# A change to a kernel

A Trainium2 kernel in raw Bass. Each change is traced through the code before it is run; then its result is given, and at the end why.

## The inputs

From the reference program:

~~~python
D_MODEL = 1024
BATCH = 1
SEQ = 512
DEPTH = 1
GRID_W = 64
HEAD_DIM = 64
A_HEADS = D_MODEL // (2 * HEAD_DIM)
A_KV_HEADS = A_HEADS // 4
A_WINDOW = 128
A_BLOCK = 128
B_HEADS = D_MODEL // (2 * HEAD_DIM)
B_KH_MAX = 8
B_KW = 16
D_FF = 4 * D_MODEL
EPS = 1e-6
A_WIDTH = A_HEADS * HEAD_DIM
A_KV_WIDTH = A_KV_HEADS * HEAD_DIM
B_WIDTH = B_HEADS * HEAD_DIM
IN_WIDTH = A_WIDTH + 2 * A_KV_WIDTH + 3 * B_WIDTH + 2 * D_MODEL
DEPTH_2 = 2
N_Q_HEADS = 8
N_KV_HEADS = 2
GQA_GROUP = N_Q_HEADS // N_KV_HEADS
ATTN_WIDTH = N_Q_HEADS * HEAD_DIM
KV_WIDTH = N_KV_HEADS * HEAD_DIM
N_CONV_GROUPS = 8
CONV_WIDTH = N_CONV_GROUPS * HEAD_DIM
MIX_WIDTH = ATTN_WIDTH + CONV_WIDTH
CONV_K = 3
WINDOW = 128
BLOCK = 128
D_FF_2 = 2816
NORM_EPS = 1e-6
Q_END = ATTN_WIDTH
K_END = Q_END + KV_WIDTH
V_END = K_END + KV_WIDTH
CB_END = V_END + CONV_WIDTH
CC_END = CB_END + CONV_WIDTH
CH_END = CC_END + CONV_WIDTH
IN_WIDTH_2 = CH_END
_drawn_inputs = setup_inputs
def setup_inputs(seed=0):
    out = dict(first_inputs(seed))
    for name, value in second_inputs(seed + 1).items():
        if name != "x":
            out[name + "_2"] = value
    return out
def setup_inputs(seed=0):
    import zlib
    import numpy as np
    out = dict(_drawn_inputs(seed))
    spreads = {}
    factors = {'norm_mix': 5.75,
     'b_gate': 21.407,
     'sink': 8.0,
     'rpb': 4.143,
     'attn_sink_2': 3.43,
     'norm_mlp': 6.297}
    for name, (base, spread) in spreads.items():
        noise = np.random.default_rng([zlib.crc32(name.encode()), seed]).standard_normal(out[name].shape)
        drawn = base * np.exp(spread * noise) if base else spread * noise
        out[name] = __import__('jax').numpy.asarray(drawn.astype(out[name].dtype))
    for name, factor in factors.items():
        out[name] = (out[name] * factor).astype(out[name].dtype)
    return out
~~~

## The kernel

This version passes the check below. Parts that the changes do not touch are left out, as marked.

~~~python
from contextlib import ExitStack
from dataclasses import dataclass
import numpy as np
from concourse import mybir
F32 = mybir.dt.float32
F32R = mybir.dt.float32r
ALU = mybir.AluOpType
ACT = mybir.ActivationFunctionType
AX_X = mybir.AxisListType.X
P = 128
TOKENS = 512
D_MODEL = 1024
HEAD = 64
HEADS = 8
KV_HEADS = 2
GROUP = HEADS // KV_HEADS
BLOCK = 128
BLOCKS = TOKENS // BLOCK
KT = D_MODEL // P
FF_CHUNK = 8
FF_RING = FF_CHUNK + 2
FF1_TILES = 4096 // P
FF2_TILES = 2816 // P
LAYERS_2 = 2
EPS = 1e-6
SCALE = HEAD ** -0.5
MASKED = 1e30
UNIT = KT * P
UNITS_HELD = 3
Z_RING = 5
WARMING = 11
GRID_W = 64
GRID_R = TOKENS // GRID_W
WIN_W = 16
BLOCK_C = BLOCK // GRID_R
SPAN_C = 2 * BLOCK_C
REL_C = 31
REL_PAD = (BLOCK_C - 1 + SPAN_C) * GRID_R
REL_ROWS = GRID_R * HEADS
FINAL = 8
HALF_BLOCK = BLOCK // 2
WINDOW_1 = [(max(0, i - 1) * BLOCK, (min(BLOCKS, i + 2) - max(0, i - 1)) * BLOCK) for i in range(BLOCKS)]
WINDOW_2 = [(max(0, i - 1) * BLOCK, (i + 1 - max(0, i - 1)) * BLOCK) for i in range(BLOCKS)]
WINDOW_B = [(0, BLOCK + HALF_BLOCK)] + [(i * BLOCK - HALF_BLOCK, 2 * BLOCK) for i in (1, 2)] + \
           [((BLOCKS - 1) * BLOCK - HALF_BLOCK, BLOCK + HALF_BLOCK)]
CHUNKS_V = [(j * BLOCK, BLOCK) for j in range(BLOCKS)]
CHUNKS_VB = [(0, HALF_BLOCK)] + [(j * BLOCK - HALF_BLOCK, BLOCK) for j in range(1, BLOCKS)] + \
            [(TOKENS - HALF_BLOCK, HALF_BLOCK)]
def whole_chunks(windows):
    return [[(s // BLOCK + c, c * BLOCK, BLOCK) for c in range(n // BLOCK)] for s, n in windows]
KEYS = {"a": WINDOW_1, "b": WINDOW_B, "c0": WINDOW_2, "c1": WINDOW_2}
CHUNKS = {"a": whole_chunks(WINDOW_1), "c0": whole_chunks(WINDOW_2), "c1": whole_chunks(WINDOW_2),
          "b": [[(i, 0, CHUNKS_VB[i][1]), (i + 1, CHUNKS_VB[i][1], CHUNKS_VB[i + 1][1])] for i in range(BLOCKS)]}
SINK = {"a": 0, "b": None, "c0": 1, "c1": 2}
EXP_SCALE = {"a": SCALE, "b": 1.0, "c0": SCALE, "c1": SCALE}
BUFFERS = {"a": 1, "b": 1, "c0": 2, "c1": 2}
MIX_NORM = {"a": 0, "c0": 3, "c1": 6}
GAIN = {0: 0, 1: 1, 3: 4, 4: 5, 5: 6, 6: 7, 7: 8}
class Signal:
    def __init__(self, handle, step=1):
        self.s, self.step, self.value, self.at = handle, step, 0, {}
    def will(self, key):
        assert key not in self.at, key
        self.value += self.step
        self.at[key] = self.value
    def __getitem__(self, key):
        return self.at[key]
class Once:
    def __init__(self, engine):
        self.e, self.had = engine, {}
    def wait_ge(self, semaphore, value):
        if value > self.had.get(semaphore.name, 0):
            self.had[semaphore.name] = value
            self.e.wait_ge(semaphore, value)
@dataclass
class Result:
    unit: int
    k_tiles: int
    columns: int
    source: tuple
    bank: int
    bank_before: int | None
    x_before: int | None = None
class Plan:
    SIGNALS = {
        "fetch": (), "split_first": ("first_hi", "first_lo"), "split_v": ("w_hi", "w_lo_v"), "split_g": ("w_hi", "w_lo_g"), "k_step": (), "k_last": (),
        "h_tile": ("h_hi", "h_lo"), "gain_product": ("gain_product",),
        "square_first": ("squared",), "square_zero": ("squared", "square_sum"), "square": ("squared", "square_sum"), "square_last": ("squared",),
        "scaled_first": ("scaled_squared",), "scaled": ("scaled_squared", "scaled_sum"),
        "norm": ("norm_summed", "rooted", "rms_inv"),
        "norm_twice": ("norm_summed", "scaled_summed", "mean_part", "mean_mixed", "rooted", "rms_inv"),
        "norm_first": ("first_rooted", "rms_first"), "rescale": ("rescaled",),
        "stack": ("stacked_hi",), "stack_lo": ("stacked_lo",), "v_evac": (), "v_turn": ("turned", "v_copied"),
        "project": ("project_hi",), "project_lo": ("project_lo",),
        "gate": ("gated",), "merge_a": (), "merge_b": ("merged", "mg_hi", "mg_lo"), "residual": (),
        "relu": ("positive_squared", "act_hi", "act_lo"), "silu": ("silued",), "product": ("product", "act_hi", "act_lo"),
        "conv_c": (), "conv_h": ("conv_u",), "conv_own": ("conv_own",), "conv_earlier": ("conv_back_1", "conv_back_2"),
        "conv_b": ("conv_out",), "conv_hi": ("project_hi",), "conv_lo": ("project_lo",), "pad_conv": ("conv_padded",),
        "score": ("scored", "biased"), "mask_bias": ("bias_half", "bias_masked"), "softmax": ("row_max", "sink_max", "neg_max", "sink_shift"),
        "exps": ("exped",), "turn": ("turned", "turn_copied"), "multiply": ("multiplied",),
        "normalise": ("row_total", "row_inv", "normalised"), "turn_out": ("turned", "y_hi"), "y_lo": ("y_lo",),
        "sinks_8": ("sinks_8",), "rel_bias": ("rel_spread",), "dist_2": (),
        "warm_root": (), "output": ("norm_summed", "rooted", "inverted"),
    }
    OF_SINKS = ("sink_max", "sink_shift", "row_total")
    def __init__(self, signals, units):
        self.sig, self.units, self.jobs = signals, units, []
        self.results, self.z_uses, self.banks = [], [], {}
        self.split_job, self.lo_by, self.unit_result = "split_v", {}, {}
        self.hidden, self.hidden_until = {}, []
        self.turns, self.values, self.scores, self.groups, self.chunks = [], [], [], {}, {}
        self.slot, self.beside = 0, []
        self.current, self.ready_results, self.pending_norm = 0, [], None
        self.h_last, self.x_result, self.phase_result = {}, {}, {}
    def add(self, job, key=(), r=None, z=None):
        self.jobs.append((job, key, r, z))
        for name in self.SIGNALS[job]:
            if name not in self.OF_SINKS or SINK[key[0]] is not None:
                self.sig[name].will(key)
        if r is not None and job not in ("k_step", "k_last"):
            self.sig["evacuated"].will(r)
    def value(self, name, key):
        return self.sig[name].s, self.sig[name].at[key]
    def later(self, slots, job, *key):
        self.beside.append((self.slot + slots, job, key))
        self.beside.sort(key=lambda step: step[0])
    def next_slot(self):
        while self.beside and self.beside[0][0] <= self.slot:
            self.run(*self.beside.pop(0)[1:])
        self.slot += 1
    def finish_beside(self):
        while self.beside:
            self.run(*self.beside.pop(0)[1:])
# ... lines 134 to 140 left out
        if job in ("turn", "turn_out", "v_turn"):
# ... lines 142 to 149 left out
            self.chunks.setdefault(BUFFERS[key[0]], []).append(key)
        self.add(job, key)
        if job == "score" and key[3] == GROUP - 1:
            name, i, g, _ = key
            if name == "b" and i in (0, 2):
                self.add("mask_bias", (i + 1, g))
            self.add("softmax", (name, i, g))
            self.later(2, "exps", name, i, g)
        elif job == "multiply" and key[2:] == (1, len(CHUNKS[key[0]][key[1]]) - 1):
            self.add("normalise", key[:2])
        elif job == "turn_out":
            self.later(1, "y_lo", *key)
        elif job == "conv_hi":
            self.later(2, "conv_lo", *key)
    def z(self, name, key):
        self.z_uses.append((name, key))
        return len(self.z_uses) - 1
    def z_free(self, j):
        name, key = self.z_uses[j - Z_RING]
        return self.value(name, key)
    def split(self, u):
        self.lo_by[u] = "w_lo_g" if self.split_job == "split_g" else "w_lo_v"
        self.add(self.split_job, u)
    def next_unit(self, r, slots=1):
        u = self.current
        self.unit_result[u] = r
        self.current += 1
        if u + UNITS_HELD < len(self.units):
            self.add("fetch", u + UNITS_HELD)
            self.later(slots, "split", u + UNITS_HELD)
    def result(self, unit, k_tiles, columns, source, bank=None):
        r = len(self.results)
        if bank is None:
            bank = (r if r < UNITS_HELD else r - 1) % 3
        self.results.append(Result(unit, k_tiles, columns, source, bank, self.banks.get(bank)))
        self.banks[bank] = r
        return r
    def steps(self, r, ks, slots=True):
        for k in ks:
            last = k == self.results[r].k_tiles - 1
            self.add("k_last" if last else "k_step", k, r)
            if last:
                self.sig["mm_done"].will(r)
            elif slots:
                self.next_slot()
    def dense(self, k_tiles, columns, source, closes_unit=True, bank=None):
        r = self.result(self.current, k_tiles, columns, source, bank)
        self.steps(r, range(k_tiles))
        if closes_unit:
            self.next_unit(r)
        self.next_slot()
        return r
    def dense_pair(self, k_tiles, source):
        pair = [self.result(self.current + n, k_tiles, 0, source) for n in range(2)]
        for r in pair:
            self.steps(r, range(k_tiles - 1))
        for r in pair:
            self.steps(r, [k_tiles - 1])
            self.next_unit(r, 0)
            self.next_slot()
        return pair
    def dense_h(self, s):
        if self.ready_results:
            return self.ready_results.pop(0)
        r = self.dense(KT, 0, ("h", s))
        self.h_last[s] = r
        if self.pending_norm is not None:
            self.norm(self.pending_norm)
            self.pending_norm = None
        return r
    def dense_first(self):
        results = [self.result(u, KT, 0, ("h", 0)) for u in range(UNITS_HELD)]
        for k in range(KT):
            self.add("h_tile", (0, k))
            self.add("split_first", k)
        for k in range(KT):
            self.square(0, k)
# ... lines 227 to 238 left out
    def norm(self, s):
        if s != 2:
            self.values.append(("rooted", s))
            self.add("norm", s, None, self.z("rms_inv", s))
            return
        self.values.append(("first_rooted", ()))
        self.turns.append(("norm_twice", s))
        self.add("norm_twice", s, None, (self.z("rooted", s), self.z("rms_inv", s)))
        self.later(12, "norm_first")
        for m in range(KT):
            self.later(16 + 4 * m, "rescale", m)
    def square(self, s, m):
        if m == 0:
            self.add("square_first", (s, m))
        else:
            self.add("square" if s > 0 else "square_zero", (s, m), None, self.z("square_sum", (s, m)))
    def norm_tile(self, s, m):
        self.add("h_tile", (s, m))
        self.square(s, m)
        if s == 2:
            if m == 0:
                self.add("scaled_first", (s, m))
            else:
                self.add("scaled", (s, m), None, self.z("scaled_sum", (s, m)))
    def output_norm_tile(self, m):
        if m < KT - 1:
            self.square(FINAL, m)
        else:
            self.add("square_last", (FINAL, m), None, self.z("norm_summed", FINAL))
        if m == KT - 2:
            self.add("warm_root")
    def stack(self, s, what):
        r = self.dense_h(s)
        self.add("stack", (s, what), r, self.z("stacked_lo", (s, what)))
        self.later(2, "stack_lo", s, what)
    def project_v(self, s, t, first):
        r = self.dense_h(s)
        starts = range(0, len(CHUNKS_V if t is None else CHUNKS_VB), 4)
        self.add("v_evac", (s, t), r, self.z("turned", (s, t, starts[-1])))
        for n, c in enumerate(starts):
            self.later(first + 2 * n, "v_turn", s, t, c)
    def project(self, s, what, t):
        r = self.dense_h(s)
        self.add("project", (what, t), r, self.z("project_lo", (what, t)))
        self.later(2, "project_lo", what, t)
    def qkv_gqa(self, s, after_v):
        self.stack(s, "k")
        self.project_v(s, None, after_v)
        for t in range(4):
            self.stack(s, t)
    def attend(self, name, first, period, delay):
        for i in range(BLOCKS):
            chunks = range(len(CHUNKS[name][i]))
            for g in range(2):
                at = first + period * (2 * i + g)
                for n in range(GROUP):
                    self.later(at + n, "score", name, i, g, n)
                for c in chunks:
                    self.later(at + delay + 2 * c, "turn", name, i, g, c)
                for c in chunks:
                    self.later(at + delay + 3 + 2 * c, "multiply", name, i, g, c)
            self.later(at + delay + 2 * len(chunks) + 5, "turn_out", name, i)
    def out_projection(self, source, s):
        for m in range(KT):
            self.residual(m, self.dense(KT, 0, source))
            self.norm_tile(s, m)
    def residual(self, m, r):
        self.add("residual", m, r)
        self.results[r].x_before = self.x_result.get(m)
        self.x_result[m] = r
# ... lines 309 to 313 left out
        self.split_job = "split_g"
# ... lines 315 to 332 left out
        self.split_job = "split_v"
# ... lines 334 to 350 left out
        self.split_job = "split_g"
# ... lines 352 to 363 left out
        self.split_job = "split_v"
# ... lines 365 to 387 left out
    def hidden_tile(self, s, t):
        key, place = (s, t), len(self.hidden)
        self.hidden[key] = place
        r = self.dense_h(s)
        if s == 1:
            self.add("relu", key, r, (self.z("positive_squared", key), self.z("act_lo", key)))
            return
        silu = self.z("silued", key), self.z("product", key)
        self.add("silu", key, r, silu)
        r = self.dense_h(s)
        self.add("product", key, r, (silu[1], self.z("act_lo", key)))
    def hidden_free(self, key):
        s, t = key
        place = self.hidden[key]
        return self.phase_result[s] if t < FF_RING else self.hidden_until[place - FF_RING]
# ... lines 403 to 415 left out
def half(n):
    return slice(HEAD * n, HEAD * n + HEAD)
def block(i):
    return slice(i * BLOCK, (i + 1) * BLOCK)
def by_column(ap):
    return ap.rearrange("p (r c) -> p c r", r=GRID_R)
def column_major(ap):
    return ap.rearrange("p (c r) -> p c r", r=GRID_R)
def place(name, h):
    return h if name == "b" else 2 * (h % GROUP) + h // GROUP
def value_head(name, h):
    return h if name == "b" else h // GROUP
def two_blocks(nc, dram, out):
    stack = ExitStack()
    with stack:
        def sbuf(name, shape, dt=F32, on=stack):
            return on.enter_context(nc.sbuf_tensor(name, shape, dt))
        def signal(name, step=1):
            return Signal(stack.enter_context(nc.semaphore(name)), step)
# ... lines 435 to 458 left out
        all_hi = sbuf("w_hi", [P, UNITS_HELD, UNIT], F32R)
        all_lo = sbuf("w_lo", [P, UNITS_HELD, UNIT], F32R)
        w_raw, w_hi, w_lo = ([t[:, i, :] for i in range(UNITS_HELD)] for t in (all_raw, all_hi, all_lo))
        scaled_sum = sbuf("scaled_sum", [P, TOKENS])
        rms_inv = sbuf("rms_inv", [P, TOKENS])
# ... lines 464 to 496 left out
            v2 = sbuf("v2", [P, BLOCKS, KV_HEADS, HEAD], F32, on)
            probs_t2 = sbuf("probs_t2", [P, 2, TOKENS], F32, on)
            out_q2 = sbuf("out_q2", [P, TOKENS], F32, on)
            probs_2 = sbuf("probs_2", [P, 3, GROUP, 2 * BLOCK], F32, on)
            cv_hi = sbuf("cv_hi", [P, 4, TOKENS], F32R, on)
            cv_lo = sbuf("cv_lo", [P, 4, TOKENS], F32R, on)
            conv_c = sbuf("conv_c", [P, TOKENS], F32, on)
            conv_y = sbuf("conv_y", [P, TOKENS], F32, on)
            conv_u = sbuf("conv_u", [P, TOKENS + 2], F32, on)
            dist_2 = sbuf("dist_2", [P, 2 * BLOCK], F32, on)
        bank = [stack.enter_context(nc.psum_tensor(f"bank{i}", [P, TOKENS], F32)) for i in range(8)]
        dense_bank, score_bank, turn_bank, value_bank = bank[0:4], bank[3:5], bank[5:7], bank[7]
        names = dict.fromkeys(name for of in Plan.SIGNALS.values() for name in of)
        signals = {name: signal(name) for name in [*names, "mm_done", "evacuated", "ones_set", "eps_set", "rel_cleared", "spread", "rms_spread", "output_done"]}
        landed = [signal(f"w_landed{i}", 16) for i in range(UNITS_HELD)]
        first_landed = [signal(f"first_landed{q}", 16) for q in range(KT)]
        x_landed = [signal(f"x_landed{m}", 16) for m in range(KT)]
        x_back = [signal(f"x_back{m}", 16) for m in range(KT)]
        in_landed = {name: signal(f"{name}_landed", 16) for name in
                     ("gains", "identity", "dist_1", "sinks", "gate_bias", "conv_w", "dist_2", "rel", "bias")}
        signals["rel_kept"] = signal("rel_kept", 16)
        out_stored = signal("out_stored", 16)
        units = plan_units(dram)
        plan = Plan(signals, units)
        jobs = plan.all()
        done = plan.value
        signals["rel_kept"].will(())
        queries = {"a": qa, "c0": q2, "c1": q2}
        keys_hi = {"a": ka_hi, "c0": k2_hi, "c1": k2_hi}
        keys_lo = {"a": ka_lo, "c0": k2_lo, "c1": k2_lo}
        values = {"a": va, "b": vb, "c0": v2, "c1": v2}
        probs_of = {1: probs_1, 2: probs_2}
        turned_of = {1: probs_t1, 2: probs_t2}
        out_q_of = {1: out_q1, 2: out_q2}
        y_hi_of = {"a": qa[:, 0:4, :], "b": qb_hi[:, :, :], "c0": q2[:, 0:4, :], "c1": q2[:, 0:4, :]}
        y_lo_of = {"a": qa[:, 4:8, :], "b": qb_lo[:, :, :], "c0": q2[:, 4:8, :], "c1": q2[:, 4:8, :]}
        name_of = {0: "a", 3: "c0", 6: "c1"}
        def operand(source, k):
            if source[0] == "h":
                return h_hi[:, k, :], h_lo[:, k, :], ("h_lo", (source[1], k))
            if source[0] == "y":
                return y_hi_of[source[1]][:, k, :], y_lo_of[source[1]][:, k, :], ("y_lo", (source[1], BLOCKS - 1))
            if source[0] == "mg":
# ... lines 540 to 548 left out
        def product_pairs(name, h):
            if name == "b":
                t, at = h // 2, half(h % 2)
                return [(qs[at, t, :], ks[at, t, :]) for qs, ks in ((qb_hi, kb_hi), (qb_hi, kb_lo), (qb_lo, kb_hi))]
            kv = h // GROUP
            return [(queries[name][:, h, :], keys_hi[name][:, kv, :]), (queries[name][:, h, :], keys_lo[name][:, kv, :])]
        def scores_need(name, h):
            return ("project_lo", ("qb", h // 2)) if name == "b" else ("stacked_lo", (MIX_NORM[name], h % GROUP))
        def values_need(name):
            return ("v_copied", (0, 3, 4)) if name == "b" else ("v_copied", (MIX_NORM[name], None, 0))
# ... lines 559 to 563 left out
        def turn_freed(n):
            job, key = plan.turns[n]
            if job == "norm_twice":
                return done("mean_mixed", key)
            return done({"v_turn": "v_copied", "turn": "turn_copied", "turn_out": "y_lo"}[job], key)
        def score_free(n):
            if n < 2:
                return done("evacuated", UNITS_HELD)
            return done("biased", plan.scores[n - 2])
        def stats(t, i, g):
            return t[:, i % 2, 4 * g:4 * g + 4]
        def by_place(t, name, i, g):
            first, step = place(name, 4 * g), place(name, 4 * g + 1) - place(name, 4 * g)
            return t[:, i % 2, first:first + 3 * step + 1:step]
        def x_is(s, m):
            if s == 0:
                return x_landed[m].s, 16
            return done("evacuated", x_of[s, m])
        x_of = {}
        for job, key, r, _ in jobs:
# ... lines 584 to 587 left out
        def stack_copies(s, what):
            name = name_of[s]
            q, k_hi, k_lo = queries[name], keys_hi[name], keys_lo[name]
            if what == "k":
                return ([(kv, k_hi[half(to), kv, :]) for kv in range(KV_HEADS) for to in range(2)],
                        [(kv, k_hi[half(kv), kv, :], k_lo[half(to), kv, :]) for kv in range(KV_HEADS) for to in range(2)])
            tile = [q[:, what, :], q[:, GROUP + what, :]]
            return ([(n, tile[n][half(n), :]) for n in range(2)],
                    [(n, tile[n][half(n), :], tile[n][half(1 - n), :]) for n in range(2)])
        def project_parts(key):
            what, t = key
            if what == "qb":
                return qb_hi[:, t, :], qb_lo[:, t, :]
            if what == "kb":
                return kb_hi[:, t, :], kb_lo[:, t, :]
            return cv_hi[:, t, :], cv_lo[:, t, :]
        def first_part(q):
            return slice(P * q, P * q + P)
        def gate_buffer(n):
            return (gates_a if n < KT else gates_b)[:, n % 2, :]
        def h_gain(s, m):
            return gain_product[:, m:m + 1] if s == 2 else gains[:, GAIN[s], m:m + 1]
        def tensor_program(engine):
# ... lines 611 to 614 left out
            for job, key, r, zs in jobs:
                if job in ("k_step", "k_last"):
# ... lines 617 to 619 left out
                    if u < UNITS_HELD:
                        pe.wait_ge(*done("first_lo", k))
                    if k == 0:
                        if u >= UNITS_HELD:
                            pe.wait_ge(*done(plan.lo_by[u], u))
                        if result.bank_before is not None:
                            pe.wait_ge(*done("evacuated", result.bank_before))
# ... lines 627 to 719 left out
        for job, key, r, zs in jobs:
            if job == "v_evac":
                v_result[key], v_buffer[key] = r, zs
        def scalar_program(engine):
            act = Once(engine)
            act.wait_ge(signals["eps_set"].s, 1)
            engine.activation(root_ready[:, :], eps_col[:, :], ACT.Copy)
            def buffer(j):
                if j >= Z_RING:
                    act.wait_ge(*plan.z_free(j))
                return z[j % Z_RING][:, :]
            def square(key, to, m, event, scale=1.0):
                act.wait_ge(*x_is(*key))
                engine.activation(to, x[:, m, :], ACT.Square, scale=scale).then_inc(event.s, 1)
            for job, key, r, zs in jobs:
                if job == "split_first":
                    act.wait_ge(first_landed[key].s, 16)
                    engine.activation(all_hi[:, :, first_part(key)], all_raw[:, :, first_part(key)], ACT.Copy).then_inc(signals["first_hi"].s, 1)
                elif job in ("split_v", "split_g"):
                    u = key
                    s, width = u % UNITS_HELD, units[u][1]
                    act.wait_ge(landed[s].s, 16 * (u // UNITS_HELD))
                    act.wait_ge(*done("mm_done", plan.unit_result[u - UNITS_HELD]))
                    engine.activation(w_hi[s][:, 0:width], w_raw[s][:, 0:width], ACT.Copy).then_inc(signals["w_hi"].s, 1)
                elif job == "h_tile":
                    s, m = key
                    act.wait_ge(*x_is(s, m))
                    act.wait_ge(in_landed["gains"].s, 16)
                    if s > 0:
                        act.wait_ge(*done("mm_done", h_until[s]))
                    if s == 2:
                        act.wait_ge(*done("gain_product", ()))
                    engine.activation(h_hi[:, m, :], x[:, m, :], ACT.Copy, scale=h_gain(s, m)).then_inc(signals["h_hi"].s, 1)
                elif job == "square_first":
                    s, m = key
                    if s > 0:
                        act.wait_ge(*done("norm_summed", s - 1))
                    square(key, square_sum[:, :], m, signals["squared"])
                elif job in ("square", "square_zero", "square_last"):
                    square(key, buffer(zs), key[1], signals["squared"])
                elif job == "scaled_first":
                    square(key, scaled_sum[:, :], key[1], signals["scaled_squared"], gains[:, 2, key[1]:key[1] + 1])
                elif job == "scaled":
                    square(key, buffer(zs), key[1], signals["scaled_squared"], gains[:, 2, key[1]:key[1] + 1])
                elif job == "norm":
                    act.wait_ge(*done("norm_summed", key))
                    act.wait_ge(signals["eps_set"].s, 1)
                    engine.activation(buffer(zs), value_bank[:, :], ACT.Sqrt, bias=eps_col[:, :], scale=1 / D_MODEL).then_inc(signals["rooted"].s, 1)
                elif job == "norm_twice":
                    act.wait_ge(*done("mean_mixed", key))
                    engine.activation(buffer(zs[1]), z[zs[0] % Z_RING][:, :], ACT.Sqrt, bias=0.0, scale=1.0).then_inc(signals["rooted"].s, 1)
                elif job == "norm_first":
                    engine.activation(buffer(zs), value_bank[:, :], ACT.Sqrt, bias=eps_col[:, :], scale=1 / D_MODEL).then_inc(signals["first_rooted"].s, 1)
                elif job == "stack":
                    act.wait_ge(*done("evacuated", r))
                    copies, _ = stack_copies(*key)
                    for n, hi in copies:
                        copy = engine.activation(hi, z[zs % Z_RING][half(n), :], ACT.Copy)
                    copy.then_inc(signals["stacked_hi"].s, 1)
                elif job == "v_turn":
# ... lines 780 to 790 left out
                    for a, b, rows in runs:
                        copy = engine.activation(to[0:rows, c0 + a:c0 + b, heads[0]:heads[1] + 1, :],
                                                 turn_bank[at % 2][0:rows, a * P:b * P].rearrange("p (c h d) -> p c h d", c=b - a, h=2), ACT.Copy)
                    copy.then_inc(signals["v_copied"].s, 1)
                elif job == "project":
                    act.wait_ge(*done("evacuated", r))
                    engine.activation(project_parts(key)[0], z[zs % Z_RING][:, :], ACT.Copy).then_inc(signals["project_hi"].s, 1)
                elif job == "conv_hi":
                    act.wait_ge(*done("conv_out", key))
                    engine.activation(cv_hi[:, key[1], :], z[conv_buffer[key] % Z_RING][:, :], ACT.Copy).then_inc(signals["project_hi"].s, 1)
                elif job == "conv_own":
                    layer, f = key
                    act.wait_ge(*done("conv_u", key))
                    act.wait_ge(in_landed["conv_w"].s, 16)
                    if f > 0:
                        act.wait_ge(*done("conv_out", (layer, f - 1)))
                    engine.activation(conv_y[:, :], conv_u[:, 2:TOKENS + 2], ACT.Copy, scale=conv_w[:, layer, f, 2:3]).then_inc(signals["conv_own"].s, 1)
                elif job == "gate":
                    n = key
# ... lines 810 to 819 left out
                elif job == "merge_b":
                    act.wait_ge(*done("merged", key))
                    engine.activation(mg_hi[:, key, :], z[zs % Z_RING][:, :], ACT.Copy).then_inc(signals["mg_hi"].s, 1)
                elif job == "relu":
                    place_ = plan.hidden[key] % FF_RING
# ... lines 825 to 829 left out
                    act.wait_ge(*done("mm_done", plan.hidden_free(key)))
                    engine.activation(act_hi[:, place_, :], squared, ACT.Copy).then_inc(signals["act_hi"].s, 1)
                elif job == "silu":
                    act.wait_ge(*done("evacuated", r))
                    act.wait_ge(*plan.z_free(zs[1]))
                    engine.activation(z[zs[1] % Z_RING][:, :], z[zs[0] % Z_RING][:, :], ACT.Silu).then_inc(signals["silued"].s, 1)
                elif job == "product":
                    act.wait_ge(*done("product", key))
                    act.wait_ge(*done("mm_done", plan.hidden_free(key)))
                    engine.activation(act_hi[:, plan.hidden[key] % FF_RING, :], z[zs[1] % Z_RING][:, :], ACT.Copy).then_inc(signals["act_hi"].s, 1)
                elif job == "exps":
                    name, i, g = key
# ... lines 842 to 854 left out
                elif job == "turn":
# ... lines 856 to 858 left out
                    if n >= 2:
                        act.wait_ge(*done("multiplied", plan.chunks[BUFFERS[name]][n - 2]))
                    engine.activation(turned_of[BUFFERS[name]][0:rows, n % 2, :], turn_bank[at % 2][0:rows, :], ACT.Copy).then_inc(signals["turn_copied"].s, 1)
                elif job == "turn_out":
                    name, i = key
                    act.wait_ge(*done("turned", key))
                    engine.activation(y_hi_of[name][:, :, block(i)], turn_bank[turn_at[job, key] % 2][:, :].rearrange("p (t n) -> p t n", t=4),
                                      ACT.Copy).then_inc(signals["y_hi"].s, 1)
                elif job == "warm_root":
                    act.wait_ge(signals["eps_set"].s, 1)
                    engine.activation(root_ready[:, :], eps_col[:, :], ACT.Sqrt)
                elif job == "output":
                    act.wait_ge(*done("norm_summed", FINAL))
                    engine.activation(token_root[:, :], value_bank[:, 0:BLOCKS], ACT.Sqrt, bias=eps_col[:, :], scale=1 / D_MODEL).then_inc(signals["rooted"].s, 1)
        h_until, conv_buffer, merge_result = {}, {}, {}
        for s in range(1, FINAL):
            h_until[s] = plan.h_last[s - 1]
        for job, key, r, zs in jobs:
# ... lines 877 to 882 left out
        def stats_before(name, i):
            if i >= 2:
                return name, i - 2
            return {"a": None, "b": ("a", i + 2), "c0": ("b", i + 2), "c1": ("c0", i + 2)}[name]
        def vector_program(engine):
# ... lines 888 to 890 left out
            def scale_out(r, to, s, view=None):
                src, scale = dense_bank[plan.results[r].bank][:, :], rms_inv[:, :]
                if view is not None:
                    src, scale, to = view(src), view(scale), column_major(to)
                v.wait_ge(*done("rms_inv", s))
                v.wait_ge(*done("mm_done", r))
                engine.tensor_tensor(to, src, scale, ALU.mult).then_inc(signals["evacuated"].s, 1)
            def buffer(j):
                if j >= Z_RING:
                    v.wait_ge(*plan.z_free(j))
                return z[j % Z_RING][:, :]
            def rest(lo, value, hi, event):
                engine.tensor_tensor(lo, value, hi.bitcast(F32), ALU.subtract).then_inc(signals[event].s, 1)
            for job, key, r, zs in jobs:
                if job == "split_first":
                    v.wait_ge(*done("first_hi", key))
                    rest(all_lo[:, :, first_part(key)], all_raw[:, :, first_part(key)], all_hi[:, :, first_part(key)], "first_lo")
                elif job == "split_v":
                    s, width = key % UNITS_HELD, units[key][1]
                    v.wait_ge(*done("w_hi", key))
                    rest(w_lo[s][:, 0:width], w_raw[s][:, 0:width], w_hi[s][:, 0:width], "w_lo_v")
                elif job == "h_tile":
                    s, m = key
                    v.wait_ge(*done("h_hi", key))
                    engine.scalar_tensor_tensor(h_lo[:, m, :], x[:, m, :], h_gain(s, m), h_hi[:, m, :].bitcast(F32),
                                                ALU.mult, ALU.subtract).then_inc(signals["h_lo"].s, 1)
                elif job == "square_zero":
                    v.wait_ge(*done("squared", key))
# ... lines 919 to 1096 left out
                        engine.scalar_tensor_tensor(x[:, m, :], x[:, m, :], gains[:, 9, m:m + 1], score_bank[0][:, :],
                                                    ALU.mult, ALU.mult).then_inc(signals["output_done"].s, 1)
        stack_buffer, project_buffer, first_rescaled = {}, {}, None
        for job, key, r, zs in jobs:
            if job == "stack":
                stack_buffer[key] = zs
            elif job == "project":
                project_buffer[key] = zs
            elif job == "rescale":
                first_rescaled = max(q for q, result in enumerate(plan.results) if result.source[:2] == ("act", 1))
        def factor(r):
            return 0.5 if plan.results[r].source[0] == "act" and plan.results[r].source[1] > 1 else 1.0
        def out_before(name, i):
            if i > 0:
                return name, i - 1
            return {"a": None, "b": ("a", BLOCKS - 1), "c0": None, "c1": ("c0", BLOCKS - 1)}[name]
        def gpsimd_program(engine):
            pool = Once(engine)
            for job, key, r, zs in jobs:
                if job == "split_g":
                    s, width = key % UNITS_HELD, units[key][1]
                    pool.wait_ge(*done("w_hi", key))
                    engine.tensor_tensor(w_lo[s][:, 0:width], w_raw[s][:, 0:width], w_hi[s][:, 0:width].bitcast(F32),
                                         ALU.subtract).then_inc(signals["w_lo_g"].s, 1)
                elif job in ("square", "scaled"):
                    scaled = job == "scaled"
                    to = (scaled_sum if scaled else square_sum)[:, :]
                    name = "scaled_squared" if scaled else "squared"
                    pool.wait_ge(*done(name, key))
                    if key[1] > 1:
                        pool.wait_ge(*done("scaled_sum" if scaled else "square_sum", (key[0], key[1] - 1)))
                    engine.tensor_tensor(to, to, z[zs % Z_RING][:, :], ALU.add).then_inc(signals["scaled_sum" if scaled else "square_sum"].s, 1)
                elif job == "rel_bias":
                    rel_in, rel_out = (z[j % Z_RING] for j in zs)
                    for j in zs:
                        pool.wait_ge(*plan.z_free(j))
                    for i in range(GRID_R):
                        engine.dma_start(rel_in[i * HEADS:(i + 1) * HEADS, 0:GRID_R * REL_C].rearrange("h (a b) -> h a b", a=GRID_R),
                                         dram["rpb"][:, GRID_R - 1 - i:2 * GRID_R - 1 - i, :]).then_inc(in_landed["rel"].s, 16)
                    engine.memset(rel_out[0:REL_ROWS, 0:REL_PAD], 0.0).then_inc(signals["rel_cleared"].s, 1)
                    pad = GRID_R * GRID_R
                    pool.wait_ge(in_landed["rel"].s, 16 * GRID_R)
                    pool.wait_ge(signals["rel_cleared"].s, 1)
                    engine.tensor_copy(rel_out[0:REL_ROWS, pad:pad + REL_C * GRID_R].rearrange("p (d r) -> p d r", r=GRID_R),
                                       rel_in[0:REL_ROWS, 0:GRID_R * REL_C].rearrange("p (r d) -> p d r", r=GRID_R)).then_inc(signals["rel_spread"].s, 1)
                    pool.wait_ge(*done("rel_kept", ()))
                    for c in range(BLOCK_C):
                        off = (BLOCK_C - 1 - c) * GRID_R
                        engine.dma_start(rel_bias[c * GRID_R:(c + 1) * GRID_R, :, :],
                                         dram["rel_scratch"].rearrange("(r h) x -> r h x", h=HEADS)[:, :, off:off + 2 * BLOCK]).then_inc(in_landed["bias"].s, 16)
                elif job == "mask_bias":
# ... lines 1148 to 1150 left out
                    heads = lambda t, a, b: t[:, 4 * g:4 * g + 4, :].rearrange("p h (j r) -> p h j r", r=GRID_R)[:, :, a:b, :]
                    pool.wait_ge(in_landed["bias"].s, 16 * BLOCK_C)
                    if i == 0:
                        pool.wait_ge(*done("multiplied", ("a", BLOCKS - 1, 1, len(CHUNKS["a"][BLOCKS - 1]) - 1)))
                    else:
                        pool.wait_ge(*done("biased", ("b", i - 1, g, GROUP - 1)))
                    for (a, b), sign, base, event in ((lower, 1, GRID_R - 1, "bias_half"), (upper, -1, (WIN_W - 1) * GRID_R, "bias_masked")):
                        in_place = i == 1 and sign < 0
                        if sign < 0:
                            pool.wait_ge(*done("bias_half", key))
                        engine.affine_select(out=heads(masked_bias, a - first, b - first),
                                             in_=heads(masked_bias, a, b) if in_place else heads(rel_bias, a, b),
                                             compare_op=ALU.is_ge, fill=-MASKED, base=base + sign * GRID_R * a,
                                             pattern=[[0, 4], [sign * GRID_R, b - a], [0, GRID_R]], channel_multiplier=-sign).then_inc(signals[event].s, 1)
                elif job == "merge_b":
                    m = key
                    pool.wait_ge(*done("merged", m))
                    engine.dma_start(x[:, m, :], dram["x"][m * P:(m + 1) * P, :]).then_inc(x_back[m].s, 16)
                elif job == "conv_h":
                    layer, f = key
                    pool.wait_ge(*done("evacuated", r))
                    if f > 0:
                        pool.wait_ge(*done("conv_back_2", (layer, f - 1)))
                    engine.tensor_tensor(conv_u[:, 2:TOKENS + 2], z[zs % Z_RING][:, :], conv_c[:, :], ALU.mult).then_inc(signals["conv_u"].s, 1)
                elif job == "conv_b":
                    pool.wait_ge(*done("evacuated", r))
                    pool.wait_ge(*done("conv_back_2", key))
                    engine.tensor_tensor(z[zs % Z_RING][:, :], z[zs % Z_RING][:, :], conv_y[:, :], ALU.mult).then_inc(signals["conv_out"].s, 1)
        def sync_program(engine):
            sp = Once(engine)
            def fetch(u):
                s, (src, width) = u % UNITS_HELD, units[u]
                if u < 2 * UNITS_HELD:
                    sp.wait_ge(*done("first_lo", KT - 1))
                else:
                    sp.wait_ge(*done(plan.lo_by[u - UNITS_HELD], u - UNITS_HELD))
                engine.dma_start(w_raw[s][:, 0:width], src).then_inc(landed[s].s, 16)
            engine.dma_start(gains[:, :, :], dram["gains"]).then_inc(in_landed["gains"].s, 16)
            for m in range(KT):
                engine.dma_start(x[:, m, :], dram["x"][m * P:(m + 1) * P, :]).then_inc(x_landed[m].s, 16)
                engine.dma_start(all_raw[:, :, first_part(m)], dram["w_in"][0:UNITS_HELD, :, m, :].rearrange("t p n -> p t n")).then_inc(first_landed[m].s, 16)
            engine.dma_start(identity[:, :], dram["identity"]).then_inc(in_landed["identity"].s, 16)
            engine.dma_start(dist_1[:, :], dram["dist_1"]).then_inc(in_landed["dist_1"].s, 16)
# ... lines 1194 to 1216 left out
def plan_units(dram):
    units = []
    def column_tiles(w, tiles):
        units.extend((w[t].rearrange("p k n -> p (k n)"), w.shape[2] * w.shape[3]) for t in tiles)
    def down(w, chunk, size):
        for m in range(KT):
            src = w[m, :, chunk * FF_CHUNK:chunk * FF_CHUNK + size, :].rearrange("p k n -> p (k n)")
            units.append((src, size * P))
    def mlp(ups, w_down, n_tiles):
        n_chunks = -(-n_tiles // FF_CHUNK)
        done = 0
        for c in range(n_chunks):
            size = min(FF_CHUNK, n_tiles - c * FF_CHUNK)
            until = min(n_tiles, c * FF_CHUNK + size + 1)
            for t in range(done, until):
                for w in ups:
                    column_tiles(w, [t])
            done = until
            down(w_down, c, size)
    column_tiles(dram["w_in"], range(18))
    for pair in range(KT // 2):
        column_tiles(dram["w_in"], [18 + 2 * pair, 19 + 2 * pair])
        column_tiles(dram["w_proj_a"], [pair])
    for pair in range(KT // 2):
        column_tiles(dram["w_in"], [26 + 2 * pair, 27 + 2 * pair])
        column_tiles(dram["w_proj_b"], [pair])
    column_tiles(dram["w_out"], range(KT))
    mlp([dram["w_up"]], dram["w_down"], FF1_TILES)
    for layer in range(LAYERS_2):
        mlp([dram["ffn1_wg"][layer], dram["ffn1_wu"][layer]], dram["ffn1_wd"][layer], FF2_TILES)
        column_tiles(dram["w_in_2"][layer], range(18))
        column_tiles(dram["w_out_2"][layer], range(KT))
        mlp([dram["ffn2_wg"][layer], dram["ffn2_wu"][layer]], dram["ffn2_wd"][layer], FF2_TILES)
    return units
def tiled(w, width=P, columns=None, rows=None):
    if rows is not None:
        w = w[rows]
    if columns is not None:
        w = w[:, columns]
    k, n = w.shape
    return np.ascontiguousarray(w.reshape(k // P, P, n // width, width).transpose(2, 1, 0, 3))
def head_order():
    return np.concatenate([np.arange(HEAD) + HEAD * h for m in range(GROUP) for h in (m, m + GROUP)])
def distances():
    query = np.arange(BLOCK)[:, None]
    both = np.abs(query + BLOCK - np.arange(3 * BLOCK)[None, :])
    past = query + BLOCK - np.arange(2 * BLOCK)[None, :]
    return (np.where(both <= BLOCK, both, MASKED).astype(np.float32),
            np.where((past >= 0) & (past < BLOCK), past, MASKED).astype(np.float32))
def kernel(**inputs):
# ... lines 1267 to 1270 left out
    width = HEADS * HEAD
# ... lines 1272 to 1313 left out
    dram = {name: nc.dram_tensor(f"{name}_dram", v.shape, mybir.dt.from_np(v.dtype), kind="ExternalInput").ap()
            for name, v in arrays.items()}
    dram["rel_scratch"] = nc.dram_tensor("rel_scratch_dram", (GRID_R * HEADS, REL_PAD), F32, kind="Internal").ap()
    out = nc.dram_tensor("out_dram", (D_MODEL, TOKENS), F32, kind="ExternalOutput").ap()
# ... lines 1318 to 1321 left out
~~~

## The check

Each version is built for the chip and then run in the instruction-level simulator with its race detector on. The run must end, and the outputs must be finite and agree with the reference within bounds. A version can fail by a data race, a semaphore race, a deadlock, NaN or inf, wrong values, a read of memory that it has not written, or a refusal by the build. The simulator fills memory that was never written with NaN and refuses most reads of bytes that still belong to an earlier tile.

## Change 1, to the kernel above

~~~diff
--- before.py
+++ after.py
@@ -83,7 +83,7 @@
     x_before: int | None = None
 class Plan:
     SIGNALS = {
-        "fetch": (), "split_first": ("first_hi", "first_lo"), "split_v": ("w_hi", "w_lo_v"), "split_g": ("w_hi", "w_lo_g"), "k_step": (), "k_last": (),
+        "fetch": (), "split_first": ("first_hi", "first_lo"), "split_v": ("w_hi", "w_lo_v"), "split_g": ("w_hi", "w_minus"), "k_step": (), "k_last": (),
         "h_tile": ("h_hi", "h_lo"), "gain_product": ("gain_product",),
         "square_first": ("squared",), "square_zero": ("squared", "square_sum"), "square": ("squared", "square_sum"), "square_last": ("squared",),
         "scaled_first": ("scaled_squared",), "scaled": ("scaled_squared", "scaled_sum"),
@@ -168,8 +168,10 @@
         name, key = self.z_uses[j - Z_RING]
         return self.value(name, key)
     def split(self, u):
-        self.lo_by[u] = "w_lo_g" if self.split_job == "split_g" else "w_lo_v"
+        self.lo_by[u] = f"w_added{u % UNITS_HELD}" if self.split_job == "split_g" else "w_lo_v"
         self.add(self.split_job, u)
+        if self.split_job == "split_g":
+            self.sig[self.lo_by[u]].will(u)
     def next_unit(self, r, slots=1):
         u = self.current
         self.unit_result[u] = r
@@ -515,6 +517,8 @@
         in_landed = {name: signal(f"{name}_landed", 16) for name in
                      ("gains", "identity", "dist_1", "sinks", "gate_bias", "conv_w", "dist_2", "rel", "bias")}
         signals["rel_kept"] = signal("rel_kept", 16)
+        for i in range(UNITS_HELD):
+            signals[f"w_added{i}"] = signal(f"w_added{i}", 16)
         out_stored = signal("out_stored", 16)
         units = plan_units(dram)
         plan = Plan(signals, units)
@@ -741,6 +745,9 @@
                     act.wait_ge(landed[s].s, 16 * (u // UNITS_HELD))
                     act.wait_ge(*done("mm_done", plan.unit_result[u - UNITS_HELD]))
                     engine.activation(w_hi[s][:, 0:width], w_raw[s][:, 0:width], ACT.Copy).then_inc(signals["w_hi"].s, 1)
+                    if job == "split_g":
+                        act.wait_ge(*done("w_hi", u))
+                        engine.activation(w_lo[s][:, 0:width], w_hi[s][:, 0:width].bitcast(F32), ACT.Copy, scale=-1.0).then_inc(signals["w_minus"].s, 1)
                 elif job == "h_tile":
                     s, m = key
                     act.wait_ge(*x_is(s, m))
@@ -1115,9 +1122,8 @@
             for job, key, r, zs in jobs:
                 if job == "split_g":
                     s, width = key % UNITS_HELD, units[key][1]
-                    pool.wait_ge(*done("w_hi", key))
-                    engine.tensor_tensor(w_lo[s][:, 0:width], w_raw[s][:, 0:width], w_hi[s][:, 0:width].bitcast(F32),
-                                         ALU.subtract).then_inc(signals["w_lo_g"].s, 1)
+                    pool.wait_ge(*done("w_minus", key))
+                    engine.dma_start(w_lo[s][:, 0:width].bitcast(F32), w_raw[s][:, 0:width], accum_op=ALU.add).then_inc(signals[f"w_added{s}"].s, 16)
                 elif job in ("square", "scaled"):
                     scaled = job == "scaled"
                     to = (scaled_sum if scaled else square_sum)[:, :]
~~~

### Trace

1. Hunks in order.
 - `SIGNALS["split_g"]` becomes `("w_hi", "w_minus")`, so `w_lo_g` goes and `w_minus` comes.
 - `split` sets `lo_by[u]` to `w_added{u % 3}` for a `split_g` unit and calls `.will(u)` on it.
 - Three signals `w_added0..2` with step 16 are created.
 - ScalarE gains a second activation, `w_lo[s] = -w_hi[s]`, with a wait on its own `w_hi`.
 - The GpSimd subtraction becomes an accumulating DMA from `w_raw[s]` into `w_lo[s]` bitcast to F32. It waits for `w_minus` and increments `w_added{s}` by 16.
 - No PSUM bank, pool tag or tensor shape changes.

2. Names. `names` is collected from `SIGNALS`, so `w_minus` gets a semaphore. The `w_added` loop stands before `plan = Plan(signals, units)`, and `Plan` keeps that same dict, so `self.sig["w_added0"]` exists when planning runs. `self.add` registers `w_hi` and `w_minus` once per unit. `w_added{s}` is registered once by the new lines, and `will` asserts uniqueness; one `split` per unit keeps it. No printed line still names `w_lo_g`. Parts of `run`, `tensor_program` and `sync_program` are left out, so a leftover use there cannot be seen.

3. Semaphore count. The distinct names in `SIGNALS` come to about 61, with 8 more listed beside them. `landed` 3, `first_landed` 8, `x_landed` 8, `x_back` 8, `in_landed` 9, `rel_kept` and `out_stored` give about 107. Three more make 110, under the 256 on the core, of which some are reserved.

4. Values. `plan_units` gives 18+12+12+8 = 50 units, then 32+32 = 64, then twice 68+26+68 = 324, so 438 units. A slot holds 146 of them, so `w_added{s}` can reach at most 2336. `landed[s]` already reaches 16·146 on the same scale. For the n-th `split_g` unit in a slot, `will` yields 16n and the DMA adds 16, which agrees.

5. First `split_g` unit u in slot s, after a `split_v` unit u-3. ScalarE waits `landed[s]` at 16·(u//3), then `mm_done` of `plan.unit_result[u - UNITS_HELD]`. It writes `w_hi[s]`, waits `done("w_hi", u)`, reads `w_hi[s]` and writes `w_lo[s]`. Could TensorE still read the old `w_lo[s]`? The `mm_done` wait names the last result that used unit u-3, and matmuls complete in program order. VectorE's old write of `w_lo[s]` preceded those matmuls through `pe.wait_ge(*done(plan.lo_by[u], u))`. Both old accesses are therefore ordered before the new write.

6. Same-engine read after write on ScalarE: the negation reads what the preceding activation wrote. `act.wait_ge(*done("w_hi", u))` has a new value for every unit, so `Once` emits it. The increment is attached to the producer. Nothing later in this engine's queue is needed to satisfy it, so no cycle forms.

7. GpSimd then runs `pool.wait_ge(*done("w_minus", key))`. The second activation carries that increment, so the destination holds `-w_hi` before the accumulate reads it. `w_raw[s]` had landed before ScalarE's first activation, so the source is ordered through the same chain. The removed `w_hi` wait is implied by the stronger `w_minus` wait. The removed engine instruction read `w_hi`; ScalarE now reads it, before `w_minus`.

8. Can `w_raw[s]` be refetched while the accumulating DMA still reads it? `fetch(u+3)` for later units runs `sp.wait_ge(*done(plan.lo_by[u - UNITS_HELD], u - UNITS_HELD))`, which is now the full 16 of `w_added{s}`. The Trainium skill's DMA page says that only the full increment means all data landed. For units 3 to 5 the wait is `first_lo`, as units 0 to 2 never go through `split`.

9. Could two DMAs in flight share one semaphore? Units u and u+1 use different slots and different `w_added`. Unit u+3 shares the slot, but its add needs `w_minus` of u+3, which needs `landed` of u+3, hence `fetch(u+3)`, hence `w_added{s}` complete for u. TensorE's wait for u also passed, since ScalarE waited for `mm_done` of u's last result. A partial count from u+3 therefore cannot meet a wait meant for u. A single shared semaphore would not have had this property.

10. Transition back to `split_v` at u, with `split_g` at u-3. VectorE waits for `w_hi` of u, whose activation followed `mm_done` of u-3, whose matmuls followed `w_added{s}`. The accumulate's write to `w_lo[s]` is ordered before VectorE's write. A middle trip in which both are `split_g` has ScalarE's negation after the same `mm_done`, which closes it too.

11. Legality of the DMA. Accumulation is allowed only from GpSimd, and this one is issued there. Source and bitcast destination are both F32, so there is no cast. Width is 1024 for every unit that this DMA serves, under the 2048-element accumulate limit. The 128 partitions outermost give k = 16. Every destination element is named once, and no other access of those bytes is unordered. All memory is SBUF. Writing through PSUM does not occur.

12. Values. `w_hi` is the rounded weight, its negation is exact, and `-hi + raw` equals the former `raw - hi` in fp32. The one difference is that the former output was rounded on write to F32R, while the DMA writes plain F32 bytes into a tensor that TensorE consumes as F32R. The residual's own low bits matter at about the square of the rounding step, so the outputs should hardly move. Whether the builder demands that every producer of an F32R matmul operand rounds is another question: the Trainium skill does not say, and no printed line settles it. It stays an open build risk.

13. Neighbours on GpSimd. `square`, `scaled`, `conv_h` and `mask_bias` have their own waits, and none relied on the subtraction's result. The `x_back` DMA touches `x` with its own semaphores. VectorE two-port modes can delay descriptor writing, which costs time only. The issue of this DMA does not hold the queue for its own data, so no new cycle arises through the Pool.

14. Weighing. Every ordering and counting suspicion closed. The riskiest new access is the accumulate into `w_lo[s]`. It is closed on its near side by the `w_minus` wait and on its far side by `lo_by[u]` naming `w_added{s}` in both TensorE's wait and the fetch wait. The remaining doubt is a build refusal over unrounded F32R operands, or a leftover name in an unseen line. The forecast is a pass.

Verdict before the run: it passes the check (chance of passing: 66 in 100).

### Result

The version passed the check. It also gave the right result on a Trainium2 chip.

## Why change 1 passed

A near version failed with a semaphore race:

~~~text
SemaphoreRace: SP (I-19547) waits for semaphore $207 w_lo_added >= 16, which can be met by Pool (I-19124) (incremented it to 16) and also by Pool (I-19126) (incremented it to 32): on hardware the wait may pass after either.
~~~

From that version to this one:

~~~diff
--- before.py
+++ after.py
@@ -84,5 +84,5 @@
 class Plan:
     SIGNALS = {
-        "fetch": (), "split_first": ("first_hi", "first_lo"), "split_v": ("w_hi", "w_lo_v"), "split_g": ("w_hi", "w_minus", "w_lo_g"), "k_step": (), "k_last": (),
+        "fetch": (), "split_first": ("first_hi", "first_lo"), "split_v": ("w_hi", "w_lo_v"), "split_g": ("w_hi", "w_minus"), "k_step": (), "k_last": (),
         "h_tile": ("h_hi", "h_lo"), "gain_product": ("gain_product",),
         "square_first": ("squared",), "square_zero": ("squared", "square_sum"), "square": ("squared", "square_sum"), "square_last": ("squared",),
@@ -169,6 +169,8 @@
         return self.value(name, key)
     def split(self, u):
-        self.lo_by[u] = "w_lo_g" if self.split_job == "split_g" else "w_lo_v"
+        self.lo_by[u] = f"w_added{u % UNITS_HELD}" if self.split_job == "split_g" else "w_lo_v"
         self.add(self.split_job, u)
+        if self.split_job == "split_g":
+            self.sig[self.lo_by[u]].will(u)
     def next_unit(self, r, slots=1):
         u = self.current
@@ -516,5 +518,6 @@
                      ("gains", "identity", "dist_1", "sinks", "gate_bias", "conv_w", "dist_2", "rel", "bias")}
         signals["rel_kept"] = signal("rel_kept", 16)
-        signals["w_lo_g"] = signal("w_lo_added", 16)
+        for i in range(UNITS_HELD):
+            signals[f"w_added{i}"] = signal(f"w_added{i}", 16)
         out_stored = signal("out_stored", 16)
         units = plan_units(dram)
@@ -1121,5 +1124,5 @@
                     s, width = key % UNITS_HELD, units[key][1]
                     pool.wait_ge(*done("w_minus", key))
-                    engine.dma_start(w_lo[s][:, 0:width].bitcast(F32), w_raw[s][:, 0:width], accum_op=ALU.add).then_inc(signals["w_lo_g"].s, 16)
+                    engine.dma_start(w_lo[s][:, 0:width].bitcast(F32), w_raw[s][:, 0:width], accum_op=ALU.add).then_inc(signals[f"w_added{s}"].s, 16)
                 elif job in ("square", "scaled"):
                     scaled = job == "scaled"
~~~

The easiest place to break is the completion count of the accumulating DMA. After `pool.wait_ge(*done("w_minus", key))`, GpSimd issues the add for unit u and can issue the next unit's add while the first is in flight. The near version counted all of them on one semaphore, `w_lo_added`. Its message says that SP's wait for 16 can be met by Pool I-19124 (to 16) and by I-19126 (to 32). In the printed lines SP waits on this count only in `fetch`, so a pass on the wrong add would let `w_raw[s]` be overwritten while the right add still reads it.

Here `self.lo_by[u] = f"w_added{u % UNITS_HELD}"` and `.then_inc(signals[f"w_added{s}"].s, 16)` give each slot its own count. The next add in that slot, for u+3, needs `w_minus` of u+3, hence `landed[s]`, hence `fetch(u+3)`, which first waits for u's full 16. So two adds on one `w_added{s}` are never in flight together.

The deciding rule comes from the message, and the Trainium skill's DMA page agrees: DMAs in flight that share a semaphore can fill each other's count, so each in-flight slot whose DMA is waited for alone needs its own. The destination is ordered by `mm_done` before the negation and by `w_minus` before the add.

The trace in hindsight. The forecast was right. Step 9 decided it: it follows the chain from u+3's add back to u's full count and says that a single shared semaphore would lack this, which the near run shows. Step 4 is false at "`landed[s]` already reaches 16·146": units 0 to 2 arrive through `first_landed`, so a slot has 145 fetches and the count ends at 16·145 = 2320. Its 2336 for `w_added{s}` is only a loose ceiling. The result settles the doubt of step 12 for this DMA, whether the builder takes the F32R operand `w_lo[s]` written by this add from `w_raw[s]`, and that of step 2 about a leftover `w_lo_g` in left-out lines. Step 12's estimate of the effect on the outputs was a guess; the check shows only that they stay within the bounds.

To carry over. When a compute instruction is replaced by a DMA whose issue does not wait for the previous one, check that each buffer slot whose DMA is waited for alone has its own completion semaphore, and that the next DMA on that semaphore cannot be issued until the previous full count has been reached.
